# A change to a kernel

A Trainium2 kernel in Tile. Each change is traced through the code before it is run; then its result is given, and at the end why.

## The inputs

From the reference program:

~~~python
D_MODEL = 1024
BATCH = 1
SEQ = 1024
DEPTH = 1
DEC_BATCH = 8
DEC_SEQ = 16
PAST_LEN = 512
CHUNK = 64
EPS = 1e-6
LRU_WIDTH = D_MODEL // 2
LRU_BLOCKS = 8
LRU_BLOCK_W = LRU_WIDTH // LRU_BLOCKS
CONV_W = 4
LRU_C = 8.0
N_HEADS = 8
N_KV_HEADS = 2
HEAD_DIM = 64
ATTN_WIDTH = N_HEADS * HEAD_DIM
N_IDX_HEADS = 8
IDX_DIM = 64
TOPK_MAX = 256
Q_BLOCK = 128
ROPE_THETA = 10000.0
D_FF = ((8 * D_MODEL // 3 + 255) // 256) * 256
PROJ_SIZES = (LRU_WIDTH, LRU_WIDTH, N_HEADS * HEAD_DIM, N_KV_HEADS * HEAD_DIM,
              N_KV_HEADS * HEAD_DIM, N_IDX_HEADS * IDX_DIM, IDX_DIM, N_IDX_HEADS)
D_IN = sum(PROJ_SIZES)
kernel_name = "hymba_rglru_dsa_streaming_step"
_drawn_inputs = setup_inputs
def setup_inputs(seed: int = 0) -> dict:
    key = jax.random.key(seed)
    ks = jax.random.split(key, 24)
    f32 = jnp.float32
    nrm = lambda kk, shape, s: jax.random.normal(kk, shape, f32) * s
    a8 = jax.random.uniform(ks[10], (LRU_WIDTH,), f32, 0.9, 0.999)
    a_base = a8 ** (1.0 / LRU_C)
    return {
        "x_prompt": nrm(ks[0], (BATCH, SEQ, D_MODEL), 1.0),
        "x_sample": nrm(ks[1], (DEC_BATCH, DEC_SEQ, D_MODEL), 1.0),
        "cache_k": nrm(ks[2], (DEC_BATCH, PAST_LEN, N_KV_HEADS, HEAD_DIM), 1.0),
        "cache_v": nrm(ks[3], (DEC_BATCH, PAST_LEN, N_KV_HEADS, HEAD_DIM), 1.0),
        "cache_kidx": nrm(ks[4], (DEC_BATCH, PAST_LEN, IDX_DIM), 1.0),
        "state_h": nrm(ks[5], (DEC_BATCH, LRU_WIDTH), 0.5),
        "state_conv": nrm(ks[6], (DEC_BATCH, CONV_W - 1, LRU_WIDTH), 1.0),
        "norm_mix": 1.0 + nrm(ks[7], (D_MODEL,), 0.01),
        "w_in": nrm(ks[8], (D_MODEL, D_IN), D_MODEL ** -0.5),
        "conv_w": nrm(ks[9], (CONV_W, LRU_WIDTH), CONV_W ** -0.5),
        "conv_b": nrm(ks[11], (LRU_WIDTH,), 0.01),
        "w_rg": nrm(ks[12], (LRU_BLOCKS, LRU_BLOCK_W, LRU_BLOCK_W), LRU_BLOCK_W ** -0.5),
        "b_rg": nrm(ks[13], (LRU_BLOCKS, LRU_BLOCK_W), 0.01),
        "w_ig": nrm(ks[14], (LRU_BLOCKS, LRU_BLOCK_W, LRU_BLOCK_W), LRU_BLOCK_W ** -0.5),
        "b_ig": nrm(ks[15], (LRU_BLOCKS, LRU_BLOCK_W), 0.01),
        "lru_lambda": jnp.log(a_base) - jnp.log1p(-a_base),
        "q_norm": 1.0 + nrm(ks[16], (HEAD_DIM,), 0.01),
        "k_norm": 1.0 + nrm(ks[17], (HEAD_DIM,), 0.01),
        "w_out": nrm(ks[18], (LRU_WIDTH + ATTN_WIDTH, D_MODEL), (LRU_WIDTH + ATTN_WIDTH) ** -0.5),
        "norm_ffn": 1.0 + nrm(ks[19], (D_MODEL,), 0.01),
        "w_ffn_in": nrm(ks[20], (D_MODEL, 2 * D_FF), D_MODEL ** -0.5),
        "w_ffn_out": nrm(ks[21], (D_FF, D_MODEL), D_FF ** -0.5),
    }
def setup_inputs(seed=0):
    import zlib
    import numpy as np
    out = dict(_drawn_inputs(seed))
    spreads = {}
    factors = {'norm_mix': 4.606,
     'b_rg': 34.59,
     'b_ig': 28.382,
     'q_norm': 8.0,
     'k_norm': 5.671,
     'norm_ffn': 31.77,
     'conv_b': 3.801}
    for name, (base, spread) in spreads.items():
        noise = np.random.default_rng([zlib.crc32(name.encode()), seed]).standard_normal(out[name].shape)
        drawn = base * np.exp(spread * noise) if base else spread * noise
        out[name] = __import__('jax').numpy.asarray(drawn.astype(out[name].dtype))
    for name, factor in factors.items():
        out[name] = (out[name] * factor).astype(out[name].dtype)
    return out
~~~

## The kernel

This version passes the check below. Parts that the changes do not touch are left out, as marked.

~~~python
from contextlib import ExitStack
import numpy as np
import concourse.bass as bass
import concourse.tile as tile
from concourse import mybir
from concourse._compat import with_exitstack
F32 = mybir.dt.float32
F32R = mybir.dt.float32r
BF16 = mybir.dt.bfloat16
I32 = mybir.dt.int32
I16 = mybir.dt.int16
AF = mybir.ActivationFunctionType
ALU = mybir.AluOpType
AX = mybir.AxisListType
PSUM = bass.MemoryType.PSUM
D = 1024
ND = 8
NT = 9
NP = 8
DFF = 2816
NF = DFF // 128
LW = 512
EPS = 1e-6
BIG = float(2.0 ** 100)
LOW = -3.0e38
PAST = 512
NB = 8
TS = 16
KS = PAST + TS
class Metered:
    def __init__(self, engine, kernel, name, fixed, each):
        self.engine, self.kernel, self.name, self.fixed, self.each = engine, kernel, name, fixed, each
    def __getattr__(self, op):
        f = getattr(self.engine, op)
        if op in ("dma_start", "wait", "semaphore") or not callable(f):
            return f
        def call(*args, **kw):
            n = 1
            for a in args:
                if hasattr(a, "shape") and len(a.shape) > 1:
                    n = max(n, int(np.prod(a.shape[1:])))
            each = self.each
            if self.name == "vector" and op in ("tensor_copy", "tensor_scalar") and "accum_out" not in kw:
                each *= 0.5
            if self.name == "vector" and kw.get("accum_out") is not None and args[1].dtype in (BF16, I16):
                each *= 0.5
            k = self.kernel
            start = k.now() if k.chain is None else k.chain + k.HOP
            k.fill(self.name, start)
            end = max(k.busy[self.name], start) + self.fixed + n * each
            k.busy[self.name] = end
            if k.chain is not None:
                k.chain = end
            return f(*args, **kw)
        return call
class Engines:
    def __init__(self, nc, kernel):
        self.nc = nc
        for name, fixed, each in (("vector", 0.07, 0.00104), ("scalar", 0.2, 0.00072), ("gpsimd", 0.05, 0.0012)):
            kernel.busy[name] = 0.0
            setattr(self, name, Metered(getattr(nc, name), kernel, name, fixed, each))
    def __getattr__(self, x):
        return getattr(self.nc, x)
class Kernel:
    def __init__(self, ctx, tc, I, O):
        self.ctx, self.tc, self.I, self.O = ctx, tc, I, O
        self.pe = self.pe0 = 0.0
        self.clock = 0.0
        self.chain = None
        self.busy, self.filler, self.side, self.gap = {}, {}, [], None
        self.nc = Engines(tc.nc, self)
    def run(self, streams, width, side=(), carry=()):
        todo = list(streams)[::-1]
        act = list(carry)
        side = self.side = [[self.clock, g] for g in side]
        def due(x):
            e = self.filler.get(x[1])
            return x[0] if e is None else max(x[0], self.busy[e] - self.SLACK)
        while todo or act:
            while todo and len(act) < width:
                act.append([self.clock, todo.pop()])
            self.clock = max([self.clock] + [b - self.QUEUE for b in self.busy.values()])
            for x in list(side):
                if due(x) <= self.clock:
                    lat = next(x[1], None)
                    if lat is None:
                        side.remove(x)
                    else:
                        x[0] = self.clock + lat
            x = next((a for a in act if a[0] <= self.clock), None)
            if x is None:
                x = min(act, key=lambda a: a[0])
                t = min([x[0]] + [due(a) for a in side])
                if t < x[0]:
                    self.clock = max(self.clock, t)
                    continue
                self.clock = x[0]
            self.pe0 = self.pe
            self.dbg = getattr(self, "dbg", 0) + 1
            if self.dbg > 100000:
                raise RuntimeError(str([(a[1].__name__, a[1].gi_frame.f_lineno, {k: v for k, v in a[1].gi_frame.f_locals.items() if isinstance(v, (int, str))}) for a in act + side if a[1].gi_frame]) + str(self.wused) + str(self.locks))
            lat = next(x[1], None)
            self.clock = self.now()
            self.pe0 = self.pe
            if lat is None:
                act.remove(x)
            else:
                x[0] = self.clock + lat
        return [x[1] for x in side]
    def now(self):
        return self.clock + self.pe - self.pe0 if self.gap is None else self.gap
    def fill(self, e, start):
        if self.gap is not None:
            return
        for x in list(self.side):
            while self.filler.get(x[1]) == e and x in self.side and not x[1].gi_running and max(x[0], self.busy[e]) + self.FILL <= start:
                self.gap, chain = max(x[0], self.busy[e]), self.chain
                self.chain = None
                lat = next(x[1], None)
                if lat is None:
                    self.side.remove(x)
                else:
                    x[0] = self.gap + lat
                self.gap, self.chain = None, chain
    FILL = 1.0
    def begin(self):
        if self.chain is None:
            self.chain = self.now()
    def end(self):
        t, self.chain = self.chain, None
        return t + self.SYNC
    def until(self, t):
        if t > self.clock:
            yield t - self.clock
    def fence(self):
        t = max(self.clock, *self.busy.values())
        for e in self.busy:
            self.busy[e] = t
    SYNC = 0.3
    HOP = 0.15
    SLACK = 1.5
    QUEUE = 6.0
    AHEAD = 2.0
    def mm(self, out, lhsT, rhs, start, stop):
        n = 1
        for v in rhs.shape[1:]:
            n *= v
        self.pe += max(n, 256 if lhsT.shape[-1] > 64 else 128) / 2400.0
        self.nc.tensor.matmul(out, lhsT, rhs, start=start, stop=stop)
    def mm4(self, out, lhsT, rhs, start, stop):
        self.pe += 4 * rhs.shape[1] / 2400.0
        self.nc.tensor.matmul(out, lhsT, rhs, start=start, stop=stop)
    def tr(self, out, in_):
        self.pe += 0.109
        n = in_.shape[0]
        self.nc.tensor.transpose(out, in_, self.ident[0:n, 0:n])
    def ps(self, n=512, name="ps"):
        return self.psum.tile([128, 512], F32, tag="b", name=name)
    def hi(self, out, in_, eng="act"):
        nc = self.nc
        if eng == "act":
            nc.scalar.activation(out, in_, AF.Copy)
        elif eng == "pool":
            nc.gpsimd.tensor_scalar(out, in_, 1.0, 0.0, op0=ALU.mult, op1=ALU.add)
        else:
            nc.vector.tensor_copy(out, in_)
    def lo(self, out, in_, hi, eng="dve"):
        if eng == "dve":
            self.nc.vector.tensor_tensor(out, in_, hi.bitcast(F32), op=ALU.subtract)
        else:
            self.pool_tt(out, in_, hi.bitcast(F32), ALU.subtract)
    def pool_tt(self, out, a, b, op):
        self.nc.gpsimd.tensor_tensor(out, a, b, op=op)
    def split(self, out, in_, he="act", le="dve"):
        self.hi(out[:, 0], in_, he)
        self.lo(out[:, 1], in_, out[:, 0], le)
    def mm3(self, out, lh, ll, rh, rl, start, stop):
        self.mm(out, ll, rh, start, False)
        self.mm(out, lh, rl, False, False)
        self.mm(out, lh, rh, False, stop)
    def newton_rsqrt(self, out, v, pool, w):
        nc = self.nc
        r = pool.tile([128, w], F32, tag="nr0", name="nr0")
        t = pool.tile([128, w], F32, tag="nr1", name="nr1")
        nc.scalar.activation(r, v, AF.Sqrt)
        nc.vector.reciprocal(r, r)
        nc.vector.tensor_tensor(t, r, r, op=ALU.mult)
        nc.vector.tensor_tensor(t, t, v, op=ALU.mult)
        nc.vector.tensor_scalar(t, t, -0.5, 1.5, op0=ALU.mult, op1=ALU.add)
        nc.vector.tensor_tensor(out, r, t, op=ALU.mult)
    def build(self, upto=99):
        ctx, tc, nc, I, O = self.ctx, self.tc, self.nc, self.I, self.O
        L = "left"
        R = "right"
        self.psum = ctx.enter_context(tc.tile_pool(name="psum", bufs=8, space=PSUM))
        self.const = ctx.enter_context(tc.tile_pool(name="const", bufs=1, side=L))
        self.dram = ctx.enter_context(tc.tile_pool(name="dram", bufs=1, space=bass.MemoryType.DRAM))
        right, yst, mid, tka, kist = (ExitStack() for _ in range(5))
        pool = lambda st, name, side, bufs=1: st.enter_context(tc.tile_pool(name=name, bufs=bufs, side=side))
# ... lines 200 to 203 left out
        self.hblk = ctx.enter_context(tc.tile_pool(name="h", bufs=6, side=L))
        tka_p = pool(tka, "tka", L)
        ki_p = pool(kist, "ki", L)
        self.wused, self.W, self.locks = 0, {}, set()
        self.consts()
        self.vhl = vk_p.tile([128, NT, 2, 128], F32R, name="vhl")
        self.kn = vk_p.tile([128, NT, 128], F32, name="kn")
        self.kss = vk_p.tile([128, NT, 2], F32, name="kss")
        self.wi = vk_p.tile([128, NT, 8], F32, name="wi")
        self.yF = yF_p.tile([128, 4, 1152], F32, name="yF")
        self.ki1 = ki_p.tile([128, 1152], F32R, name="ki1")
        self.ki2 = ki_p.tile([128, 1152], F32R, name="ki2")
        self.h = [self.h_third(self.hblk, f"h{t}") for t in range(3)]
        def close():
            for st in (kist, tka, mid, yst, right):
                st.close()
        side = [self.loader()]
        with tc.tile_pool(name="t1a", bufs=2, side=R) as tp:
# ... lines 222 to 225 left out
        self.s = {i: s_p.tile([128, KS if i == NP else 128 * (i + 1)], F32, name=f"s{i}") for i in range(2, NT)}
        groups = self.groups = [self.tk_group(n, t, a) for n, (t, a) in enumerate(self.TK)]
        widest = [max([2] + [s.shape[1] for i, s in self.s.items() for n, b in self.TK if i in n and a == b]) for a in range(2)]
        self.jk = [(tka_p if a else self.tk_p).tile([128, widest[a]], BF16, name=f"jk{a}") for a in range(2)]
        self.scored, self.masked, self.tk_done = set(), {0, 1}, set()
        self.qst, self.qst_t = {}, {}
        self.m_turn, self.m_next, self.n_sa, self.in_att, self.k_done = 0, 0, 0, False, False
        self.n_idx, self.n_sidx, self.sidx, self.sq_done = 0, 0, None, False
        topks = [self.topk(g, p) for g, p in zip(groups, self.TK_PACE)]
        side += topks
        self.filler = {x: "scalar" if a else "vector" for x, (_, a) in zip(topks, self.TK)}
        with tc.tile_pool(name="t1b", bufs=2, side=R) as tp:
            self.qs = tp.tile([64, NB, 8, TS], F32, name="qs", bufs=1)
            st = {**{i: self.index(i, tp) for i in range(2, NT)}, **{("s", b): self.sample_index(b) for b in range(NB)}}
# ... lines 240 to 242 left out
        with tc.tile_pool(name="lru", bufs=1, side=R) as tp:
# ... lines 244 to 249 left out
        self.qrs = q_p.tile([128, 2, NT, 8], F32, name="qrs")
        self.qn = q_p.tile([128, NT, 512], F32, name="qn")
        with tc.tile_pool(name="tq", bufs=2, side=R) as tp:
            prep = self.out_prep(True)
            side = [x for x in self.run(self.q_proj(tp), 3, [prep] + side) if x is not prep]
        for k in range(2):
            acc = self.hblk.tile([128, 3, D], F32, tag="h", name="acc")
            self.acc += [acc[:, i] for i in range(3)]
        k_p = pool(mid, "kst", R)
        self.k1 = k_p.tile([128, 2, 1024], F32R, name="k1")
        self.k2 = k_p.tile([128, 2, 1024], F32R, name="k2")
        self.ksT = k_p.tile([128, 2, 128], F32R, name="ksT")
        with tc.tile_pool(name="woa", bufs=2, side=R) as tp:
            kr = self.k_rope(tp)
            side = self.run([self.out_tile(i, "wa", None, True) for i in range(NT)], 2, [prep] + side + [kr])
            for _ in kr:
                pass
        if upto < 4:
            return close()
        with tc.tile_pool(name="att", bufs=1, side=R) as tp:
            self.in_att = True
            self.smp = self.hblk.tile([128, 3 * D], F32, tag="h", name="smp")
            self.smr = self.hblk.tile([128, 3 * D], F32R, tag="h", name="smr")
            self.pT_free = [self.rest[:, 2048:3072], self.smr[:, 2048:3072]]
            self.pTn = tp.tile([128, 2, 128], F32R, name="pTn")
# ... lines 275 to 286 left out
        hf_p = ctx.enter_context(tc.tile_pool(name="hf", bufs=4, side=L))
        self.hf = [self.h_third(hf_p if t else self.hblk, f"hf{t}") for t in range(3)]
        with tc.tile_pool(name="wob", bufs=2, side=R) as tp:
            self.gf = tp.tile([128, D], F32, name="gffn", bufs=1)
# ... lines 291 to 295 left out
        with tc.tile_pool(name="ffn", bufs=2, side=R) as tp:
            self.ffn(tp)
        close()
    SLOTS = 8
    W_IDX = 3
    LRU_C = 15
    K_LAT = 5.0
    W_ATT = 2
    W_OUT = 4
    INDEX_ORDER = (8, 2, 3, 4, ("s", 0), ("s", 1), 5, ("s", 2), ("s", 3), 6, ("s", 4), ("s", 5), 7, ("s", 6), ("s", 7))
    ATT_ORDER = (tuple((i, k) for i in range(6) for k in range(2)) + tuple(x for b in range(4) for x in ((6 + b // 2, b % 2), ("s", 2 * b), ("s", 2 * b + 1))))
    def loader(self):
        I = self.I
# ... lines 309 to 314 left out
        for key, n, fn in jobs:
# ... lines 316 to 319 left out
    def claim(self, n):
        while self.wused + n > self.SLOTS:
            yield 0.3
        self.wused += n
    def lock(self, *names):
        while any(x in self.locks for x in names):
            yield 0.3
        self.locks.update(names)
    def wait_w(self, *keys):
        while any(k not in self.W for k in keys):
            yield 0.5
        return [self.W[k] for k in keys]
    def consts(self):
        nc, I, c = self.nc, self.I, self.const
        self.ident = c.tile([128, 128], F32, name="ident")
        nc.sync.dma_start(self.ident, I["ident"])
    def wload(self, src_ap, shape, eng=None):
        t = self.raw.tile([128] + shape, F32, tag="raw", name="raw")
        (eng or self.nc.sync).dma_start(t, src_ap)
        return t
    def h_third(self, pool, name):
        return [pool.tile([128, 4, 2, 384], F32R, tag="h", name=f"{name}_{q}") for q in range(2)]
    def wslot(self, shape):
        return self.wr.tile([128] + shape, F32R, tag="w", name="w")
    def norm_T(self, x, xs, g, hT, off, tp):
        nc = self.nc
        ss = tp.tile([128, 2], F32, tag="ss", name="ss", bufs=4)
        self.begin()
        sq = xs if xs is not x else tp.tile([128, D], BF16, tag="sqj", name="sqj", bufs=1)
# ... lines 349 to 366 left out
    def tables(self, pool, i, g=None):
        t = pool.tile([128, 2, 64], F32, tag="tab", name="tab", bufs=2)
        self.nc.sync.dma_start(t, self.I["rope"][i].rearrange("p (a d) -> p a d", a=2))
        if g is not None:
            self.pool_tt(t, t, g, ALU.mult)
        return t
    def rope(self, out, x, tab, H, pool, e1="dve", e2="pool", e3="dve", x1=None, bufs=2):
        nc = self.nc
        def tt(e, o, a, b, op):
            if e == "dve":
                nc.vector.tensor_tensor(o, a, b, op=op)
            else:
                self.pool_tt(o, a, b, op)
        t2 = pool.tile([128, H, 64], F32, tag="rp", name="rp", bufs=bufs)
        for a, b in ((0, 32), (32, 0)):
            tt(e2, t2[:, :, a:a + 32], x[:, :, b:b + 32], tab[:, None, 1, a:a + 32].to_broadcast([128, H, 32]), ALU.mult)
        tt(e1, out, x if x1 is None else x1, tab[:, None, 0, :].to_broadcast([128, H, 64]), ALU.mult)
        tt(e3, out, out, t2, ALU.add)
    def h_lhs(self, i, d, x):
        return self.h[i // 3][d // 4][:, d % 4, x, (i % 3) * 128:(i % 3) * 128 + 128]
    def load_kv_weights(self, tp):
        nc, I = self.nc, self.I
        g = tp.tile([128, D], F32, name="gmix", bufs=1)
        self.x0 = tp.tile([128, D], F32, tag="x", name="x", bufs=4)
        nc.sync.dma_start(self.x0, self.x_src(0))
        nc.sync.dma_start(g, I["norm_mix"][None, :].to_broadcast([128, D]))
        wk = tp.tile([128, ND, 2, 328], F32R, name="wk", bufs=1)
        w_in = I["w_in"].rearrange("(d p) n -> p d n", p=128)
        for q in range(4):
            t = self.raw.tile([128, 2, 328], F32, tag="raw", name="raw")
# ... lines 397 to 401 left out
    def norm_kv(self, i, tp, g, wk):
        nc, I, O = self.nc, self.I, self.O
        if i:
            x = tp.tile([128, D], F32, tag="x", name="x", bufs=4)
# ... lines 406 to 417 left out
        kv = tp.tile([128, 328], F32, tag="kv", name="kv")
        nc.scalar.activation(kv, pk[:, :328], AF.Copy)
        tab = self.tables(tp, i)
        kr = tp.tile([128, 64], F32, tag="kr", name="kr")
# ... lines 422 to 424 left out
        sq = tp.tile([128, 128], F32, tag="sq", name="sq")
# ... lines 426 to 439 left out
    def stack_keys(self, src, k1, k2):
        nc = self.nc
        pt = self.ps()
        self.tr(pt[0:64, 0:128], src)
        p = pt[0:64, 0:128]
        nc.scalar.activation(k1[0:64], p, AF.Copy)
        nc.scalar.activation(k2[64:128], p, AF.Copy)
        nc.vector.tensor_tensor(k1[64:128], p, k1[0:64].bitcast(F32), op=ALU.subtract)
        nc.vector.tensor_tensor(k2[0:64], p, k1[0:64].bitcast(F32), op=ALU.subtract)
    def load_512(self, c0, n):
        out = []
        w_in = self.I["w_in"].rearrange("(d p) n -> p d n", p=128)
        yield from self.claim(n)
        for q in range(4):
            t = self.wload(w_in[:, 2 * q:2 * q + 2, c0:c0 + 512], [2, 512])
            for o in range(2):
                w = self.wslot([2, 512])
                self.split(w, t[:, o, :], "act", "pool")
                out.append(w)
                yield 2.0
        return out
    def index(self, i, tp):
        nc = self.nc
        w, = yield from self.wait_w("qi")
        pq = self.ps()
        for d in range(ND):
            self.mm3(pq, self.h_lhs(i, d, 0), self.h_lhs(i, d, 1), w[d][:, 0], w[d][:, 1], d == 0, d == ND - 1)
            if d % 2:
                yield 0.0
        self.n_idx += 1
        if self.n_idx == NT - 2:
            self.wused -= 8
        p3 = pq.rearrange("p (h d) -> p h d", h=8)
        tab = self.tables(tp, i)
        qs = self.yF[:, 0, 0:512].rearrange("p (h d) -> p h d", h=8)
        qr = tp.tile([128, 8, 64], F32, tag="qr", name="qr")
        self.begin()
        nc.scalar.activation(qs, p3, AF.Copy)
        self.rope(qr, qs, tab, 8, tp, x1=p3, bufs=1)
        t = self.end()
        yield 0.0
        yield from self.until(t)
        if i == NP:
            for half in range(2):
                pt = self.ps()
                for j in range(4):
                    self.tr(pt[0:64, j * 128:(j + 1) * 128], qr[:, 4 * half + j, :])
                nc.scalar.activation(self.qs[:, :, 4 * half:4 * half + 4, :].rearrange("p b h t -> p h b t"),
                                     pt[0:64, :].rearrange("p (h b t) -> p h b t", h=4, b=NB), AF.Copy)
            self.sq_done = True
            return
        self.begin()
        qe, qo = self.stack_queries(qr.rearrange("p h d -> p (h d)"), 4, tp)
        t = self.end()
        yield 0.0
        yield from self.until(t)
        W = 128 * (i + 1)
        nch = 1 if W <= 512 else 2
        n = W // nch
        s = self.s[i]
        for hh in range(8):
            for c in range(nch):
                sl = slice(c * n, (c + 1) * n)
                pc = self.ps()
                self.qk(pc[:, :n], qe, qo, hh, self.ki1[:, sl], self.ki2[:, sl])
                wc = self.wi[:, i, hh:hh + 1]
                r = tp.tile([128, 512], F32, tag="relu", name="relu", bufs=3)
                nc.scalar.activation(r[:, :n], pc[:, :n], AF.Relu)
                if hh == 0:
                    nc.vector.tensor_scalar(s[:, sl], r[:, :n], wc, None, op0=ALU.mult)
                else:
                    nc.vector.scalar_tensor_tensor(s[:, sl], r[:, :n], wc, s[:, sl], op0=ALU.mult, op1=ALU.add)
                yield 0.0
                yield from self.until(max(self.busy["scalar"], self.busy["vector"]) - self.AHEAD)
        nc.vector.memset(s[0:64, W - 64:W], LOW)
        self.scored.add(i)
    def stack_queries(self, src, npair, tp, tag="qeo"):
# ... lines 517 to 521 left out
        qeo = tp.tile([128, 2, n], F32R, tag=tag, name="qeo")
# ... lines 523 to 528 left out
    def qk(self, out, qe, qo, j, k1, k2):
        mm = self.mm
        sl = slice((j // 2) * 128, (j // 2) * 128 + 128)
        if j % 2 == 0:
            mm(out, qe[:, sl], k1, True, False)
            mm(out, qe[64:128, sl], k2[64:128], False, True)
        else:
            mm(out, qo[:, sl], k2, True, False)
            mm(out, qo[0:64, sl], k1[0:64], False, True)
    def sample_sel(self):
        nc = self.nc
        self.e16 = self.yF.rearrange("p c t -> p (c t)")[:, 4480:4480 + TS]
        nc.vector.tensor_reduce(self.e16, self.ident.rearrange("p (h q) -> p q h", h=8), axis=AX.X, op=ALU.add)
        self.wiT = self.yF.rearrange("p c t -> p (c t)")[:, 4480 + TS:4480 + TS + NB]
        wd = self.dram.tile([NB, TS, 8], F32, name="wd")
        nc.sync.dma_start(wd.rearrange("b q h -> (b q) h"), self.wi[:, NP, :])
        for h in range(8):
            nc.sync.dma_start(self.wiT[h * TS:(h + 1) * TS, :], wd[:, :, h].rearrange("b q -> q b"))
        return
        yield
    def sample_index(self, b):
        nc, I = self.nc, self.I
        while not self.sq_done:
            yield 0.5
        ring = ("si", b % 2)
        yield from self.lock(ring, "sick")
        H = KS // 2
        sc = self.yF.rearrange("p c t -> p (c t)")
        def room(o, n, k):
            o = 512 + o + n * (b % k)
            return sc[:, o:o + n]
        ck = room(0, 256, 1).rearrange("p (a d) -> p a d", a=4)
        sel = room(256, 128, 2)
        kb = room(512, KS, 2)[0:64]
        nc.sync.dma_start(ck, I["cache_kidx"][b].rearrange("(a p) d -> p a d", p=128))
        nc.gpsimd.memset(sel, 0.0)
        nc.gpsimd.tensor_scalar(sel[:, b * TS:b * TS + TS], self.e16, self.wiT[:, b:b + 1], 0.0, op0=ALU.mult, op1=ALU.add)
        yield 2.2
        pt = self.ps()
        for a in range(4):
            self.tr(pt[0:64, a * 128:(a + 1) * 128], ck[:, a, :])
        self.locks.discard("sick")
        self.begin()
        nc.scalar.activation(kb[:, :PAST], pt[0:64, :], AF.Copy)
        new = slice(1024 + TS * b, 1024 + TS * b + TS)
        nc.gpsimd.tensor_tensor(kb[:, PAST:], self.ki1[0:64, new].bitcast(F32), self.ki2[0:64, new].bitcast(F32), op=ALU.add)
        t = self.end()
        yield 0.0
        yield from self.until(t)
        rs = []
        self.begin()
        for c in range(2):
            pc = self.ps()
            o = pc[:, :H]
            self.mm4(o, self.qs[:, b].rearrange("p h t -> p (h t)"), kb[:, c * H:(c + 1) * H], True, True)
            r = room(512 + 2 * KS + c * 2 * H, H, 2)
            nc.scalar.activation(r, o, AF.Relu)
            rs.append(r)
        t = self.end()
        yield 0.0
        yield from self.until(t)
        if not self.sidx:
            self.sidx = [self.ps(), self.ps()]
        self.n_sidx += 1
        for c in range(2):
            self.mm4(self.sidx[c][:, :H], sel, rs[c], self.n_sidx == 1, self.n_sidx == NB)
        self.locks.discard(ring)
        if self.n_sidx == NB:
            for c in range(2):
                nc.scalar.activation(self.s[8][:, c * H:(c + 1) * H], self.sidx[c][:, :H], AF.Copy)
            self.scored.add(NP)
    TK = (((2, 3, 4), True), ((5, 6), False), ((7, 8), False))
    TK_PACE = (3.0, 2.0, 2.0)
    TK_AFTER = (None, None, 1)
    def tk_group(self, n, tiles, act):
        nc, tp = self.nc, self.tk_p
        g = dict(tiles=tiles, act=act, n=len(tiles), id=n)
        for dt, names in ((I32, ("cand", "cx", "d", "e")), (F32, ("cnt", "kk", "v", "c", "t", "lo", "hi"))):
            a = tp.tile([128, len(names), len(tiles)], dt, name=f"tk{n}_{names[0]}")
            for x, nm in enumerate(names):
                g[nm] = a[:, x]
        for j, i in enumerate(tiles):
            k, w = (132, KS) if i == NP else (256, 128 * (i + 1))
            nc.gpsimd.memset(g["kk"][:, j:j + 1], float(2 * k - 1 - w if act else k))
        nc.gpsimd.memset(g["cand"], 0)
        nc.gpsimd.memset(g["t"], 0.0)
        if act:
            nc.vector.tensor_scalar(g["cand"], g["cand"], -2 ** 31, None, op0=ALU.bitwise_xor)
        return g
    def topk(self, g, pace):
        nc = self.nc
        cand = g["cand"]
        after = self.TK_AFTER[g["id"]]
        while not self.scored.issuperset(g["tiles"] if g["act"] else self.s) or not (after is None or after in self.tk_done):
            yield 1.0
        if not g["act"]:
            g["key"] = self.tk_p.tile([128, max(sum(self.s[i].shape[1] for i in h["tiles"]) for h in self.groups)], BF16,
                                      tag="key", name="key", bufs=1)
            o = 0
            g["keys"] = []
            for i in g["tiles"]:
                w = self.s[i].shape[1]
                a = g["key"][:, o:o + w]
                nc.vector.tensor_copy(a, self.s[i].bitcast(BF16).rearrange("p (n x) -> p n x", x=2)[:, :, 1])
                g["keys"].append(a)
                o += w
            yield pace
        last = 0 if g["act"] else 16
        for b in range(31, last - 1, -1):
            if last < b < 31:
                nc.vector.tensor_scalar(g["cx"], cand, 1 << (b - 1), None, op0=ALU.bitwise_xor)
            self.topk_count(g, cand.bitcast(F32))
            nc.vector.scalar_tensor_tensor(g["d"], g["cnt"], 0.0, g["kk"], op0=ALU.add, op1=ALU.is_lt)
            if b == 31:
                nc.vector.tensor_scalar(g["d"], g["d"], 31, 31, op0=ALU.logical_shift_left,
                                        op1=ALU.arith_shift_right)
                nc.vector.scalar_tensor_tensor(cand, g["d"], 1 << 30, cand, op0=ALU.bitwise_xor, op1=ALU.bitwise_xor)
            else:
                nc.vector.scalar_tensor_tensor(cand, g["d"], b, g["cx"] if b > last else cand,
                                               op0=ALU.logical_shift_left, op1=ALU.bitwise_xor)
            yield pace
        if not g["act"]:
            yield from self.topk_lower(g)
            t, cx = g["t"], g["cx"].bitcast(F32)
            d = g["d"].bitcast(F32)
            for b in range(15, -1, -1):
                if b:
                    nc.vector.tensor_scalar(cx, t, float(1 << (b - 1)), None, op0=ALU.add)
                self.topk_count(g, t)
                nc.vector.scalar_tensor_tensor(d, g["cnt"], 0.0, g["kk"], op0=ALU.add, op1=ALU.is_lt)
                nc.vector.scalar_tensor_tensor(t, d, -float(1 << b), cx if b else t, op0=ALU.mult, op1=ALU.add)
                yield pace
        self.tk_done.add(g["id"])
        self.topk_threshold(g)
        yield pace
        for j in range(g["n"]):
            self.topk_mask(g, j)
            self.masked.add(g["tiles"][j])
            yield pace
    def topk_count(self, g, t):
        nc = self.nc
        for j, i in enumerate(g["tiles"]):
            w = self.s[i].shape[1]
            if g["act"]:
                nc.scalar.activation(self.jk[1][:, :w], self.s[i], AF.Sign, bias=t[:, j:j + 1],
                                     accum_out=g["cnt"][:, j:j + 1])
            else:
                nc.vector.tensor_scalar(self.jk[0][:, :w], g["keys"][j], t[:, j:j + 1], None, op0=ALU.is_ge,
                                        op1=ALU.add, accum_out=g["cnt"][:, j:j + 1])
    def topk_lower(self, g):
        nc = self.nc
        V = nc.vector
# ... lines 681 to 683 left out
        V.tensor_scalar(E, T, 0x7F800000, None, op0=ALU.bitwise_and)
        V.tensor_scalar(E.bitcast(F32), E.bitcast(F32), 2.0 ** -126, None, op0=ALU.max)
        V.tensor_scalar(S, E, 0x7F800000, None, op0=ALU.bitwise_xor)
        T, S, H = T.bitcast(F32), S.bitcast(F32), H.bitcast(F32)
        V.tensor_tensor(lo, T, H, op=ALU.min)
        V.tensor_tensor(hi, T, H, op=ALU.max)
        V.tensor_tensor(T, T, S, op=ALU.mult)
        V.tensor_scalar(c, T, 0.0, -65535.0 * 2.0 ** -22, op0=ALU.is_lt, op1=ALU.mult)
        V.scalar_tensor_tensor(c, c, 2.0 ** -7, T, op0=ALU.add, op1=ALU.add)
        for j, i in enumerate(g["tiles"]):
            s = self.s[i]
            g["keys"][j] = g["keys"][j].bitcast(I16)
            for o in range(0, s.shape[1], 512):
                a = slice(o, min(o + 512, s.shape[1]))
                x = self.jk[0].bitcast(F32)[:, 0:a.stop - o]
                V.tensor_scalar(x, s[:, a], lo[:, j:j + 1], hi[:, j:j + 1], op0=ALU.max, op1=ALU.min)
                V.tensor_scalar(x, x, S[:, j:j + 1], c[:, j:j + 1], op0=ALU.mult, op1=ALU.subtract)
                V.tensor_scalar(g["keys"][j][:, a], x, 2.0 ** 22, None, op0=ALU.mult)
                yield 1.0
    def topk_threshold(self, g):
        nc = self.nc
        v, c, t, T = g["v"], g["c"], g["t"], g["cand"].bitcast(F32)
        if not g["act"]:
            nc.vector.scalar_tensor_tensor(v, t, 2.0 ** -22, c, op0=ALU.mult, op1=ALU.add)
            nc.vector.scalar_tensor_tensor(v, v, 0.5, g["e"].bitcast(F32), op0=ALU.mult, op1=ALU.mult)
            return
        nc.vector.tensor_scalar(v, T, -1.0, None, op0=ALU.mult)
        for j, i in enumerate(g["tiles"]):
            w = self.s[i].shape[1]
            nc.vector.tensor_scalar(self.jk[0][:, :w], self.s[i], v[:, j:j + 1], None, op0=ALU.is_gt, op1=ALU.add,
                                    accum_out=c[:, j:j + 1])
        nc.vector.tensor_scalar(c, c, 256.0, 2.0 ** -24 * (1 + 2.0 ** -20), op0=ALU.is_ge, op1=ALU.mult)
        nc.vector.scalar_tensor_tensor(t, v, -1.0, v, op0=ALU.mult, op1=ALU.max)
        nc.vector.tensor_tensor(t, t, c, op=ALU.mult)
        nc.vector.tensor_tensor(v, v, t, op=ALU.add)
        nc.vector.scalar_tensor_tensor(t, v, -1.0, v, op0=ALU.mult, op1=ALU.max)
        nc.vector.tensor_scalar(t, t, 1.1754944e-38, None, op0=ALU.is_gt)
        nc.vector.tensor_tensor(v, v, t, op=ALU.mult)
    def topk_mask(self, g, j):
        nc = self.nc
        i = g["tiles"][j]
        s = self.s[i]
        w = s.shape[1]
        k = 132 if i == NP else 256
        v, c = g["v"][:, j:j + 1], g["c"][:, j:j + 1]
        eq = self.jk[0][:, :w]
        rk = self.jk[1].bitcast(I16)[:, :w] if g["act"] else g["keys"][j]
        nc.vector.tensor_scalar(eq, s, v, None, op0=ALU.is_equal)
        nc.vector.tensor_tensor_scan(rk, eq, eq, 0.0, op0=ALU.add, op1=ALU.max)
        nc.vector.tensor_scalar(s, s, v, None, op0=ALU.is_gt, op1=ALU.add, accum_out=c)
        nc.vector.tensor_scalar(c, c, -1.0, float(k), op0=ALU.mult, op1=ALU.add)
        nc.vector.scalar_tensor_tensor(eq, rk, c, eq, op0=ALU.is_le, op1=ALU.mult)
        self.pool_tt(s, s, eq, ALU.add)
        nc.gpsimd.tensor_scalar(s, s, BIG, -BIG, op0=ALU.mult, op1=ALU.add)
    def load_cols128(self, src, c0, claim, he="act", le="pool", slot=None):
        t = self.wload(src.rearrange("(d p) n -> p d n", p=128)[:, :, c0:c0 + 128], [ND, 128])
        out = []
        yield from self.claim(claim)
        for q in range(2):
            w = (slot or self.wslot)([4, 2, 128])
            self.hi(w[:, :, 0, :], t[:, 4 * q:4 * q + 4, :], he)
            self.lo(w[:, :, 1, :], t[:, 4 * q:4 * q + 4, :], w[:, :, 0, :], le)
            out.append(w)
            yield 1.0
        return out
    def proj_T(self, out, w, h):
        for d in range(ND):
            ww, hh = w[d // 4][:, d % 4], h[d // 4][:, d % 4]
            self.mm3(out, ww[:, 0, :], ww[:, 1, :], hh[:, 0, :], hh[:, 1, :],
                     d == 0, d == ND - 1)
            if d % 2:
                yield 0.0
    LRU_SEQ = tuple((k, c) for c in range(4) for k in "mg")
    LRU_COLS = tuple((512 if k == "g" else 0) + 128 * c for k, c in LRU_SEQ)
    def lru_prep(self, lp):
        nc, I = self.nc, self.I
        V, S = nc.vector, nc.scalar
        pr = self.raw.tile([40, LW], F32, tag="raw", name="pr")
# ... lines 762 to 767 left out
        nc.sync.dma_start(pr[16:40], I["state_conv"].rearrange("b j f -> (b j) f"))
        pt = self.ps()
        for c in range(4):
            self.tr(pt[:, c * 40:(c + 1) * 40], pr[:, c * 128:(c + 1) * 128])
        yield 1.0
        prm = lp.tile([128, 4, 40], F32, name="prm")
        hb = lp.tile([128, 4, 2], F32, name="hb")
# ... lines 775 to 777 left out
        e, z, sv, p = (lp.tile([128, 4], F32, name=n) for n in ("sp_e", "sp_z", "sp_s", "sp_p"))
# ... lines 779 to 793 left out
        sp2 = lp.tile([128, 4], F32, name="sp2")
        m4 = lp.tile([128, 4], F32, name="m4")
# ... lines 796 to 798 left out
    def lru(self, lp):
        self.prm = None
        self.tail = lp.tile([128, 4, 36], F32, name="tail")
        self.y_half, self.hs, self.c_free = set(), {}, self.LRU_C
        fn = {"g": self.lru_gate, "m": self.lru_main}
        return [fn[k](n, c, lp) for n, (k, c) in enumerate(self.LRU_SEQ)]
    def lru_gate(self, n, c, lp):
        w, = yield from self.wait_w(("lru", n))
        y = self.yF[:, c, :]
        for t in range(3):
            pg = self.ps()
            yield from self.proj_T(pg[:, :384], w, self.h[t])
            self.nc.scalar.activation(y[:, 384 * t:384 * t + 384], pg[:, :384], AF.Gelu_apprx_tanh)
            yield 0.0
        self.wused -= 2
        self.lru_y(c)
    def lru_y(self, c):
        if c in self.y_half:
            for t, hs in enumerate(self.hs[c]):
                y = self.yF[:, c, 384 * t:384 * t + 384]
                self.pool_tt(y, y, hs, ALU.mult)
            self.c_free += 3
        self.y_half.add(c)
    def lru_main(self, n, c, lp):
        nc, I = self.nc, self.I
        V, S = nc.vector, nc.scalar
# ... lines 825 to 829 left out
        third = lambda nm: lp.tile([128, 384], F32, tag="c", name=nm, bufs=self.LRU_C)
        braw = self.raw.tile([128, 2, 128], F32, tag="raw", name="braw")
# ... lines 832 to 835 left out
        bd = lp.tile([128, 2, 2, 128], F32R, tag="bd", name="bd", bufs=2)
# ... lines 837 to 839 left out
        def claim(k):
            while self.c_free < k:
                yield 0.3
            self.c_free -= k
        def conv(t, px):
# ... lines 845 to 848 left out
            xp = lp.tile([128, 411], F32, tag="xp", name="xp", bufs=2)
# ... lines 850 to 872 left out
            xh = lp.tile([128, 2, 384], F32R, tag="xh", name="xh", bufs=2)
# ... lines 874 to 876 left out
        def gates(t):
            xh, xc = xhs[t], xcs[t]
            tr, ti, tt = third("tr"), third("ti"), third("tt")
            G.append((tr, ti, tt))
            for k, dst in ((0, tr), (1, ti)):
                pg = self.ps()
                self.mm3(pg[:, :384], bd[:, k, 0, :], bd[:, k, 1, :], xh[:, 0], xh[:, 1], True, True)
                S.activation(dst, pg[:, :384], AF.Tanh, scale=0.5, bias=hb[:, c, k:k + 1])
            S.activation(tt, tr, AF.Tanh, scale=sp2[:, c:c + 1], bias=sp2[:, c:c + 1])
            V.scalar_tensor_tensor(ti, ti, 1.0, xc, op0=ALU.add, op1=ALU.mult)
            self.c_free += 1
# ... lines 888 to 917 left out
        s0 = lp.tile([128, NB], F32, tag="s0", name="s0", bufs=2)
# ... lines 919 to 929 left out
    def lru_out(self, lp):
        nc, O = self.nc, self.O
        pt = self.ps()
        for c in range(4):
            self.tr(pt[0:36, c * 128:(c + 1) * 128], self.tail[:, c, :])
        to = self.raw.tile([36, LW], F32, tag="raw", name="to")
        nc.vector.tensor_copy(to, pt[0:36, :])
        nc.sync.dma_start(O["conv_p"][0], to[0:3])
        nc.sync.dma_start(O["conv_s"].rearrange("b j f -> (b j) f"), to[3:27])
        nc.sync.dma_start(O["h_p"], to[27:28])
        nc.sync.dma_start(O["h_s"], to[28:36])
    def load_g(self, pool, src, name):
        g = pool.tile([128, 2, 64], F32, name=name, bufs=1)
        for o, s, n in ((g[:, 0, :], 0, 64), (g[:, 1, 0:32], 32, 32), (g[:, 1, 32:64], 0, 32)):
            self.nc.sync.dma_start(o, src[None, s:s + n].to_broadcast([128, n]))
        return g
# ... lines 946 to 958 left out
    def q_proj(self, tp):
        gq = self.load_g(tp, self.I["q_norm"], "gq")
        qss = tp.tile([128, NT, 8], F32, name="qss", bufs=1)
        self.n_q = 0
        return [self.q_tile(i, half, tp, gq, qss) for half in range(2) for i in range(NT)]
    def q_tile(self, i, half, tp, gq, qss):
# ... lines 965 to 975 left out
        sq = tp.tile([128, 4, 64], F32, tag="sq", name="sq")
# ... lines 977 to 992 left out
    def k_rope(self, tp):
        nc, I, O = self.nc, self.I, self.O
# ... lines 995 to 998 left out
        rs = tp.tile([128, NT, 2], F32, name="krs", bufs=1)
# ... lines 1000 to 1030 left out
    def load_wout(self, parts, n):
        t = self.raw.tile([128, D], F32, tag="raw", name="raw")
        for p0, r0, m in parts:
            self.nc.sync.dma_start(t[p0:p0 + m], self.I["w_out"][r0:r0 + m, :])
        ws = []
        yield from self.claim(n)
        for q in range(2):
            w = self.wslot([2, 512])
            self.split(w, t[:, q * 512:(q + 1) * 512], "act", "pool")
            ws.append(w)
            yield 1.0
        return ws
    def x_src(self, i):
        return (self.I["x_prompt"][0, i * 128:(i + 1) * 128, :] if i < NP
                else self.I["x_sample"].rearrange("b t d -> (b t) d"))
    def out_prep(self, first):
        self.ys = {}
        if first:
            while self.n_q < NT + 3:
                yield 0.3
            self.rest = self.hblk.tile([128, 3 * D], F32R, tag="h", name="rest")
            acc = self.hblk.tile([128, 3, D], F32, tag="h", name="acc")
# ... lines 1053 to 1063 left out
    def out_tile(self, i, key, tp, first):
# ... lines 1065 to 1067 left out
        while i not in self.ys:
# ... lines 1069 to 1083 left out
        if not first:
            xs = tp.tile([128, D], F32, tag="xs", name="xs", bufs=3)
            yield from self.norm_T(self.acc[i], xs, self.gf, self.hf[i // 3], (i % 3) * 128, tp)
    def attn(self, i, kv, tp):
        nc = self.nc
        W = 128 * (i + 1)
# ... lines 1090 to 1092 left out
        while not self.k_done or i not in self.masked or (kv and i not in self.qst):
# ... lines 1094 to 1104 left out
        for j in range(4):
# ... lines 1106 to 1110 left out
            m = self.wr.tile([128, 1024], F32, tag="w", name="m")
            mx = tp.tile([128, 4], F32, tag="mx", name="mx", bufs=6)
# ... lines 1113 to 1131 left out
        def flip(kt):
            pt = self.ps()
            for j in range(4):
                self.tr(pt[:, j * 128:(j + 1) * 128], pb[j][:, kt * 128:(kt + 1) * 128])
            x = self.pT_free.pop(0)
            pTs[kt] = (x, x.rearrange("p (x n) -> p x n", x=2))
            self.begin()
            self.split(pTs[kt][1], pt)
            ready[kt] = self.end()
        def product(kt):
            x, pT = pTs.pop(kt)
            self.mm3(po, self.vhl[:, kt, 0, :], self.vhl[:, kt, 1, :], pT[:, 0], pT[:, 1], kt == 0, kt == i)
            self.pT_free.append(x)
# ... lines 1145 to 1187 left out
    def sample_attn(self, b, tp):
        nc, I = self.nc, self.I
        H = KS // 2
# ... lines 1191 to 1273 left out
    def ffn(self, fp):
        nc, I, O = self.nc, self.I, self.O
        acts, w1, w2s = {}, {}, {}
        G = 2
        def drain(gen):
            while True:
                try:
                    next(gen)
                except StopIteration as e:
                    return e.value
        rest = [self.rest[:, k * 1024:(k + 1) * 1024] for k in range(3)]
        slots = [0, 0]
        def slot1(shape):
            slots[0] += 1
            k = slots[0] % 10
            if k % 5:
                return self.wslot(shape)
            return rest[k // 5].rearrange("p (a x n) -> p a x n", a=4, x=2)
        def slot2():
            slots[1] += 1
            if slots[1] % 6:
                return fp.tile([128, 2, 512], F32R, tag="w2", name="w2", bufs=4)
            return rest[2].rearrange("p (x n) -> p x n", x=2)
        def weights(f):
            if f >= NF:
                return
            w1[f] = [drain(self.load_cols128(I["w_ffn_in"], k * DFF + f * 128, 0, "act", "dve", slot1)) for k in range(2)]
            r = self.wload(I["w_ffn_out"][f * 128:(f + 1) * 128, :], [D])
            w2s[f] = []
            for q in range(2):
                w = slot2()
                self.split(w, r[:, q * 512:(q + 1) * 512])
                w2s[f].append(w)
        def ffn1(f):
            wg, wu = w1.pop(f)
            for t in range(3):
# ... lines 1310 to 1314 left out
                sg = fp.tile([128, 384], F32, tag="sg", name="sg", bufs=2)
                nc.scalar.activation(sg, pg[:, :384], AF.Silu)
                nc.vector.tensor_tensor(sg, pu[:, :384], sg, op=ALU.mult)
                a = fp.tile([128, 2, 384], F32R, tag="a", name="a", bufs=9)
# ... lines 1319 to 1347 left out
_INS = ["x_prompt", "x_sample", "cache_k", "cache_v", "cache_kidx", "state_h", "state_conv", "norm_mix", "w_in",
        "conv_w", "conv_b", "w_rg", "b_rg", "w_ig", "b_ig", "lru_lambda", "q_norm", "k_norm", "w_out", "norm_ffn",
        "w_ffn_in", "w_ffn_out"]
_OUTS = {"yp": (1, 1024, 1024), "ys": (8, 16, 1024), "k_p": (1, 1024, 2, 64), "v_p": (1, 1024, 2, 64),
         "ki_p": (1, 1024, 64), "h_p": (1, 512), "conv_p": (1, 3, 512), "k_s": (8, 16, 2, 64),
         "v_s": (8, 16, 2, 64), "ki_s": (8, 16, 64), "h_s": (8, 512), "conv_s": (8, 3, 512)}
def _constants():
    half = 32
    inv = (10000.0 ** (-np.arange(half) / half)).astype(np.float32)
    pos = np.concatenate([np.arange(1024), np.tile(512 + np.arange(16), 8)]).astype(np.float32)
    ang = (pos[:, None] * inv[None, :]).astype(np.float64)
    c, s = np.cos(ang), np.sin(ang)
    rope = np.concatenate([c, c, -s, s], axis=1).astype(np.float32).reshape(NT, 128, 128)
    return {"ident": np.eye(128, dtype=np.float32), "rope": rope}
@with_exitstack
def hymba_step(ctx, tc, I, O):
    Kernel(ctx, tc, I, O).build()
def kernel(**inputs):
# ... lines 1366 to 1368 left out
    arrays, I, O = {}, {}, {}
    given = {n: np.ascontiguousarray(inputs[n]) for n in _INS}
    given.update(_constants())
    for name, a in given.items():
        arrays[f"in_{name}_dram"] = a
        I[name] = nc.dram_tensor(f"in_{name}_dram", a.shape, mybir.dt.from_np(a.dtype), kind="ExternalInput").ap()
    for i, (name, shape) in enumerate(_OUTS.items()):
        O[name] = nc.dram_tensor(f"out_{i}_dram", shape, F32, kind="ExternalOutput").ap()
# ... lines 1377 to 1381 left out
~~~

## The check

Each version is built for the chip and then run in the instruction-level simulator with its race detector on. The run must end, and the outputs must be finite and agree with the reference within bounds. A version can fail by a data race, a semaphore race, a deadlock, NaN or inf, wrong values, a read of memory that it has not written, or a refusal by the build. The simulator fills memory that was never written with NaN and refuses most reads of bytes that still belong to an earlier tile. Tile gives a tile its slot at its first write; tiles of one tag take their slots in the order in which the code first writes them, while other ready work may be reordered; a deadlock over slots is found when the kernel is built.

## Change 1, to the kernel above

~~~diff
--- before.py
+++ after.py
@@ -35,6 +35,8 @@
         if op in ("dma_start", "wait", "semaphore") or not callable(f):
             return f
         def call(*args, **kw):
+            if self.kernel.free:
+                return f(*args, **kw)
             n = 1
             for a in args:
                 if hasattr(a, "shape") and len(a.shape) > 1:
@@ -46,7 +48,6 @@
                 each *= 0.5
             k = self.kernel
             start = k.now() if k.chain is None else k.chain + k.HOP
-            k.fill(self.name, start)
             end = max(k.busy[self.name], start) + self.fixed + n * each
             k.busy[self.name] = end
             if k.chain is not None:
@@ -67,21 +68,18 @@
         self.pe = self.pe0 = 0.0
         self.clock = 0.0
         self.chain = None
-        self.busy, self.filler, self.side, self.gap = {}, {}, [], None
+        self.busy, self.free = {}, False
         self.nc = Engines(tc.nc, self)
     def run(self, streams, width, side=(), carry=()):
         todo = list(streams)[::-1]
         act = list(carry)
-        side = self.side = [[self.clock, g] for g in side]
-        def due(x):
-            e = self.filler.get(x[1])
-            return x[0] if e is None else max(x[0], self.busy[e] - self.SLACK)
+        side = [[self.clock, g] for g in side]
         while todo or act:
             while todo and len(act) < width:
                 act.append([self.clock, todo.pop()])
             self.clock = max([self.clock] + [b - self.QUEUE for b in self.busy.values()])
             for x in list(side):
-                if due(x) <= self.clock:
+                if x[0] <= self.clock:
                     lat = next(x[1], None)
                     if lat is None:
                         side.remove(x)
@@ -90,7 +88,7 @@
             x = next((a for a in act if a[0] <= self.clock), None)
             if x is None:
                 x = min(act, key=lambda a: a[0])
-                t = min([x[0]] + [due(a) for a in side])
+                t = min([x[0]] + [a[0] for a in side])
                 if t < x[0]:
                     self.clock = max(self.clock, t)
                     continue
@@ -108,21 +106,20 @@
                 x[0] = self.clock + lat
         return [x[1] for x in side]
     def now(self):
-        return self.clock + self.pe - self.pe0 if self.gap is None else self.gap
-    def fill(self, e, start):
-        if self.gap is not None:
-            return
-        for x in list(self.side):
-            while self.filler.get(x[1]) == e and x in self.side and not x[1].gi_running and max(x[0], self.busy[e]) + self.FILL <= start:
-                self.gap, chain = max(x[0], self.busy[e]), self.chain
-                self.chain = None
-                lat = next(x[1], None)
-                if lat is None:
-                    self.side.remove(x)
-                else:
-                    x[0] = self.gap + lat
-                self.gap, self.chain = None, chain
-    FILL = 1.0
+        return self.clock + self.pe - self.pe0
+    def late(self, gen):
+        tc = self.tc
+        while True:
+            p = tc.cur_priority
+            tc.cur_priority = p + self.LATER
+            self.free = True
+            lat = next(gen, None)
+            self.free = False
+            tc.cur_priority = p
+            if lat is None:
+                return
+            yield lat
+    LATER = 3000
     def begin(self):
         if self.chain is None:
             self.chain = self.now()
@@ -231,9 +228,7 @@
         self.qst, self.qst_t = {}, {}
         self.m_turn, self.m_next, self.n_sa, self.in_att, self.k_done = 0, 0, 0, False, False
         self.n_idx, self.n_sidx, self.sidx, self.sq_done = 0, 0, None, False
-        topks = [self.topk(g, p) for g, p in zip(groups, self.TK_PACE)]
-        side += topks
-        self.filler = {x: "scalar" if a else "vector" for x, (_, a) in zip(topks, self.TK)}
+        side += [self.late(self.topk(g, p)) for g, p in zip(groups, self.TK_PACE)]
         with tc.tile_pool(name="t1b", bufs=2, side=R) as tp:
             self.qs = tp.tile([64, NB, 8, TS], F32, name="qs", bufs=1)
             st = {**{i: self.index(i, tp) for i in range(2, NT)}, **{("s", b): self.sample_index(b) for b in range(NB)}}
~~~

### Trace

1. The diff, hunk by hunk.
- `Metered.call`: while `kernel.free` is set, the instruction is emitted and `busy` and `chain` are not updated.
- `k.fill(self.name, start)` is removed, so no top-k step is traced inside another stream's engine call.
- `__init__`: `filler`, `side`, `gap` go; `free = False` comes.
- `run`: a side stream is due at `x[0]`, without the term `busy[e] - SLACK`.
- `now` loses `gap`; `fill` and `FILL` go; `late` runs each step of a generator with `tc.cur_priority` raised by 3000 and `free` set.
- `build`: the three `topk` generators are wrapped in `late`. They touch `self.s[2..8]`, `jk0`, `jk1`, tag `key` (bufs=1) and the `tk{n}_*` tiles. No shape, PSUM tile, pool size or explicit semaphore changes.

2. Are the names still defined? `self.free` is set before `Engines(tc.nc, self)`, so every `call` finds it. No printed line outside the removed blocks reads `gap`, `filler`, `self.side` or `fill`. `SLACK` stays, unused. The left-out lines of `build` and `attn` cannot be searched. `tc.cur_priority` is new: it is read, raised and restored around `next(gen, None)`. The Trainium skill does not say what the attribute does; the verdict does not rest on it beyond its being a scheduling priority.

3. Does `late` keep the generator protocol? `lat = next(gen, None)` is None only at the end: `topk` yields 1.0 or `pace` (3.0, 2.0, 2.0), `topk_lower` yields 1.0. `late` then returns and `run` removes the stream. `free` is reset before `yield lat`, so other streams are still metered. `topk` calls no `begin` or `end` in its printed lines, so `chain` is untouched.

4. Do the instructions emitted change? Group 0 (tiles 2, 3, 4, widths 384, 512, 640) runs b = 31 to 0: trip 31 has no `cx`, trip 15 writes `cx = cand ^ (1 << 14)`, trip 0 uses `cand`. Groups 1 and 2 run b = 31 to 16, `topk_lower`, then b = 15 to 0. These lists are identical to the passing version; only their place in the trace and their priority move. No operand is new, so engine legality is unchanged.

5. Can the new interleaving corrupt the shared scratch `jk[0]`? Steps of different groups alternate only at yields. Within one step:
- `topk_count` writes `jk[0][:, :w]` and keeps only `accum_out`.
- `topk_lower` writes `x`, rewrites it, reads it into `keys[j][:, a]`, then `yield 1.0`.
- `topk_mask` writes `eq`, reads it in the scan, rewrites it, reads it in `self.pool_tt(s, s, eq, ALU.add)`; the yield follows in `topk`.
No value that these steps put in `jk[0]` crosses a yield. `jk[1]` serves group 0 alone among printed lines. Width: `widest[0]` = max(768, 896, 1024, 528) = 1024 bf16, which is 512 fp32, matching the 512-wide pieces.

6. Does the lower priority let the scheduler break those orders? The GpSimd read of `eq` is followed by a VectorE overwrite from another group. Both name the tile `jk0`, so Tile records the write-after-read edge in trace order and emits the wait; a priority chooses among ready work only. The same holds for `cnt` written by ScalarE and read by VectorE. The Trainium skill, VectorE: DVE Perf Modes, warns that a same-engine read-after-write needs a semaphore; every such pair here (`cnt` to `d`, `d` to `cand`) names a tile, and Tile places those waits.

7. Are the producers traced before the first read? `topk` spins on `self.scored.issuperset(...)`. `index` adds `i` after `nc.vector.memset(s[0:64, W - 64:W], LOW)`; `sample_index` adds NP after both copies of H = 264 columns into `s[8]`, 528 in all. Consumers: `attn` spins on `i not in self.masked`, set after `topk_mask`. These flags are trace-time and hold under any pacing. The corresponding test in `sample_attn` is left out.

8. Which waits went with the removed blocks? `fill` and `due` carried none on the device; they only paced the trace. One effect: `busy` no longer holds top-k time, so `self.clock = max(..., b - QUEUE)` advances more slowly. A non-act group takes about 1 + 16 + 16 + 1 paced steps at 2.0 plus 4 (group 1: 2 + 2 pieces) or 4 (group 2: 2 + 2) steps at 1.0, about 72 clock units, plus 2 mask steps. Group 2 follows group 1, so `attn` may spin some hundreds of times at most; the limit `self.dbg > 100000` is far away. While an active stream spins with a positive yield the clock advances and side streams are stepped, so the trace ends.

9. Can tag `key` (bufs=1) deadlock or be reused early? Group 1 takes it first: 768 + 896 = 1664 columns, above group 2's 1552 and equal in rank to the maximum over groups (group 0: 1536). `self.tk_done.add(1)` comes before group 1's masks, and `rk = g["keys"][j]` still uses the first `key` tile there. Group 2 can thus trace `tensor_copy(a, ...)` into the second `key` tile before group 1's threshold-to-mask steps are traced: group 1 yields 2.0 after the threshold, group 2 polls each 1.0. So the first write of key 2 is traced ahead of group 1's scans. It needs the single slot, which is released after the scan and `scalar_tensor_tensor(eq, rk, c, eq, ...)` for tile 6.

10. Is that a cycle? Key 2's copy reads `s[7]` and writes key 2; group 1's masks touch neither, so they can be scheduled first. Group 2's first count, `tensor_scalar(self.jk[0][:, :w], g["keys"][j], ...)`, is the danger: if traced before group 1's last mask, that mask's write of `eq` waits on it, it waits on key 2, and key 2 waits on the mask. Timing with group 1's threshold step at clock T: mask 5 is due T+2, mask 6 at mask 5's step + 2. In `side` group 2 stands after group 1, so it can be stepped in the same pass as the threshold if its poll is due, which holds whenever the clock moved by 1.0 or more. Then key 2's copies are traced at T, and the count is due at T+2.

11. The pass at T+2: group 1 traces mask 5, then group 2 traces the b = 31 count, writing `jk0` and reading key 2. At T+4 group 1 traces mask 6: `tensor_scalar(eq, s, v, ...)` writes `jk0` after that count. If group 2's poll falls later, at T+d with d up to 1, the count is due at T+d+2 ≤ T+3, still before T+4. A clock jump past T+2 traces mask 5 and the count in one pass, or the count one pass later; mask 6 is due 2.0 after mask 5, and the count is due no later than that minus 1.

12. Correction to the weight of step 11: does the passing version differ here? It has the same `tk_done`, list order and paces; `fill` also walks both groups in list order, though its `while` can step group 1 several times in one gap, tracing both masks before group 2. That escape is removed. Whether the cycle can form turns on `tag="key", bufs=1` alone, and line 10's chain holds on the printed lines: count waits for the copy, the copy for the slot, the slot for mask 6's reads of `rk`, and those for `eq`, ordered after the count on `jk0`.

13. Weighing. Steps 2 to 8 close: no new operand, no race, no unwritten read. Steps 9 to 12 give a cycle over the one `key` slot under the new pacing, met at build time before any run. The doubt is that the passing version has similar pacing and avoids it. The forecast is a slot deadlock.

Verdict before the run: it deadlocks (chance of passing: 30 in 100).

### Result

The version deadlocked.

~~~text
DeadlockException: Deadlock detected!
Tile key_3301 (needed by I-3302, InstTensorCopy from kernel.py::39) is waiting for a slot of tag 'key' (without tag= or offset=, a tile's tag is its name) of pool 'tk' (bufs=1); all of that tag's slots are held by key_2036.
Tile ps_6121 (needed by I-6122, InstMatmult from kernel.py::153) is waiting for a slot of tag 'b' of pool 'psum' (bufs=8); all of that tag's slots are held by ps_6035, ps_6039, ps_6069, ps_6073, ps_6083, ps_6087, ps_6106, ps_6110.
If the tiles on a line above must be live at the same time, raise bufs= for their tag or give some of them another tag.
  line 1372, in kernel: with tile.TileContext(nc) as tc:
~~~

## Trying a fix

Step 10 found it: `key_3301`, first written by I-3302, waits for the one `key` slot held by `key_2036`. The PSUM line, with `ps_6121` waiting, is likely downstream through missing masks. Publishing `tk_done` after the masks breaks the cycle without spending SBUF on `bufs=2`.

~~~diff
--- before.py
+++ after.py
@@ -654,5 +654,4 @@
                 nc.vector.scalar_tensor_tensor(t, d, -float(1 << b), cx if b else t, op0=ALU.mult, op1=ALU.add)
                 yield pace
-        self.tk_done.add(g["id"])
         self.topk_threshold(g)
         yield pace
@@ -661,4 +660,5 @@
             self.masked.add(g["tiles"][j])
             yield pace
+        self.tk_done.add(g["id"])
     def topk_count(self, g, t):
         nc = self.nc
~~~

Group 2 now traces its `key` copy and first count only after group 1's last mask, so no `jk[0]` write that the old slot's release needs can wait on the new key. Tile count and sizes stay. Group 2 starts a few trace units later, which the polling absorbs. The remaining risk is a left-out reader of `tk_done`, or a second PSUM cycle that the first one hid; passing is more likely. Chance of passing: 83 in 100.

The patched version passed the check.

The run confirms that moving `self.tk_done.add(g["id"])` below the masks ends the deadlock; the patched version was not run on a chip. The patch cures the fault: the second key waited for those masks' reads anyway, so only an earlier trace start for group 2 is given up. The PSUM line went too, which fits "likely downstream" without proving its path. The try rests on left-out lines: of the printed lines only `topk` reads `tk_done`, and the lines of `attn` and `sample_attn` that are not printed could not be searched.

## Why change 1 failed

With `tag="key", bufs=1`, a new tile gets the slot only after the last access to the old one, so nothing which that access needs may wait on the new tile. Here the early `tk_done` lets group 2's first count, which reads the new key and writes `jk[0]`, be traced before group 1's last mask, whose write of `jk[0]` then waits for that count. Before the change only trace order protected these lines, likely through `fill`, whose `while` could step group 1 repeatedly before group 2; that was not run.

On a chip. The build stops while the instructions are being ordered, so no program exists and nothing reaches a chip.

The trace in hindsight. The forecast was right. Steps 9 to 11 decided it: early `tk_done`, one `key` slot, and the count on `jk[0]` ahead of mask 6. Step 11's "due no later than that minus 1" is false: when the copies are traced in mask 5's pass, count and mask 6 are both due 2.0 later and group 1 steps first, which avoids the cycle. Its "d up to 1" is not assured either, since a jump of the clock can step a due poll later. Likewise step 9's "traced ahead of group 1's scans" is not assured. Step 12's claim that the cycle turns on `bufs=1` "alone" is false: it also needs the early `tk_done`, and the patched version passes with `bufs=1` kept. Steps 2, 7 and 8 rested partly on left-out lines. The message names the `key` slot but does not print the trace order that closed the cycle; the link through `jk[0]` is read from the code.

To carry over. When a change repaces interleaved trace-time generators, check each tag whose slots pass from one stream to the next: nothing that the old tile's last access needs may wait on the new tile. A scratch tile shared by both streams can close such a cycle over the slot; setting the flag that starts the successor only after the holder's last access is traced is one way to prevent it.
